# A change to a kernel

A Trainium2 kernel in raw Bass. Each change is traced through the code before it is run; then its result is given, and at the end why.

## The inputs

From the reference program:

~~~python
D_MODEL = 1024
BATCH = 1
SEQ = 256
DEPTH = 2
DEC_BATCH = 8
DEC_SEQ = 4
PAST_LEN = 1024
PAGE_SIZE = 128
N_A_LAYERS = DEPTH // 2
N_B_LAYERS = DEPTH - N_A_LAYERS
N_DENSE = (DEPTH + 1) // 2
N_MOE = DEPTH // 2
A_HEADS = 8
A_DQK = D_MODEL // (2 * A_HEADS)
A_DV = D_MODEL // A_HEADS
A_CHUNK = 64
GATE_CAP = 15.0
A_PROJ = A_HEADS * (2 * A_DQK + 2 * A_DV + 2)
B_HEADS = 8
Q_LORA = 384
KV_LORA = 256
NOPE_DIM = 128
ROPE_DIM = 64
B_DV = 128
ROPE_THETA = 10000.0
Q_BLOCK = 128
SOFTMAX_SCALE = (NOPE_DIM + ROPE_DIM) ** -0.5
D_FF = 2752
N_EXPERTS = 8
TOP_K = 2
D_FF_EXPERT = 3584
EPS = 1e-6
kernel_name = "yoco_mlstm_mla_moe_step"
~~~

The reference program's inputs, by name, type and shape:

~~~text
x_prompt: float32 [1, 256, 1024]
x_sample: float32 [8, 4, 1024]
state_C: float32 [1, 8, 8, 64, 128]
state_n: float32 [1, 8, 8, 64]
state_m: float32 [1, 8, 8]
cache_ckv: float32 [80, 128, 256]
cache_krope: float32 [80, 128, 64]
page_table: int32 [8, 8]
g_norm_a: float32 [1, 1024]
w_in_a: float32 [1, 1024, 3088]
b_gate_a: float32 [1, 16]
g_head_a: float32 [1, 8, 128]
w_out_a: float32 [1, 1024, 1024]
g_kv: float32 [1024]
w_dkv: float32 [1024, 320]
g_ckv: float32 [256]
w_uk: float32 [256, 8, 128]
w_uv: float32 [256, 8, 128]
g_norm_b: float32 [1, 1024]
w_dq: float32 [1, 1024, 384]
g_q: float32 [1, 384]
w_uq: float32 [1, 384, 1536]
w_o_b: float32 [1, 1024, 1024]
g_ffn_d: float32 [1, 1024]
w_gate_d: float32 [1, 1024, 2752]
w_up_d: float32 [1, 1024, 2752]
w_down_d: float32 [1, 2752, 1024]
g_ffn_m: float32 [1, 1024]
w_router: float32 [1, 1024, 8]
w_gate_m: float32 [1, 8, 1024, 3584]
w_up_m: float32 [1, 8, 1024, 3584]
w_down_m: float32 [1, 8, 3584, 1024]
g_final: float32 [1024]
~~~

## The kernel

This version passes the check below. Parts that the changes do not touch are left out, as marked.

~~~python
from contextlib import ExitStack
import concourse.bass as bass
from concourse import mybir
# ... lines 4 to 9 stand in the diff
TP = 256
NB, NS = 8, 4
TS = NB * NS
T = TP + TS
TOK = [(0, P, 0), (P, P, 1), (TP, TS, 2)]
# ... lines 15 to 18 left out
NOPE, ROPE = 128, 64
CKV = 256
CT = CKV // P
# ... lines 22 to 29 left out
FLAST = FF - (FT - 1) * P
E = 8
FE = 3584
CW = 512
CE = FE // CW
# ... lines 35 to 40 stand in the diff
ITEMS = E + EXTRA
GAINS = [("g_norm_a", DC), ("g_head_a", H), ("g_ffn_d", DC), ("g_kv", DC), ("g_norm_b", DC), ("g_ffn_m", DC),
         ("g_ckv", CT), ("g_q", QT)]
G0, GROWS = {}, 0
for _name, _rows in GAINS:
# ... lines 46 to 49 left out
MCONSTS = [("tri", P), ("iota", P), ("eidx", 2 * E), ("kbase", 2 * E), ("valid", 3)]
C0, CCOLS = {}, 0
for _name, _cols in CONSTS:
    C0[_name] = (CCOLS, _cols)
    CCOLS += _cols
M0, MCOLS = {}, 0
# ... lines 56 to 61 stand in the diff
    ALU = mybir.AluOpType
    ACT = mybir.ActivationFunctionType
    AX = mybir.AxisListType
    with ExitStack() as ctx:
        ctx.enter_context(nc.allow_non_contiguous_dma(reason="state vectors and gate biases: a few KiB in all"))
        def sb(name, shape, dt=F32):
# ... lines 68 to 74 stand in the diff
        gT = sb("gT", [P, GROWS])
        wg = sb("wg", [P, DC, 2 * H])
        cols = sb("cols", [P, 16])
# ... lines 78 to 84 stand in the diff
        def c(name, rows=P):
            a, n = C0[name]
# ... lines 87 to 93 stand in the diff
            n = 1
            for d in dims:
                n *= d
            v = arena[0:rows, at:at + n]
            if len(dims) == 2:
                return v.rearrange("p (a b) -> p a b", a=dims[0])
            if len(dims) == 3:
                return v.rearrange("p (a b d) -> p a b d", a=dims[0], b=dims[1])
            return v
        ident, ones = c("ident"), c("ones")
        xtok = area(0, 3, D)
# ... lines 105 to 145 left out
        ukT = area(11040, H, CKV)
        ctk = [area(13248 + 2560 * k, NPG, CKV) for k in range(2)]
        crk = [area(13248 + 2560 * k + NPG * CKV, NPG, ROPE) for k in range(2)]
        acc_sq = area(0, DC, T)
        def stdv(k):
# ... lines 151 to 159 stand in the diff
        gfin = area(11296, D)
        sl = [area(12320, CW), area(12832, CW)]
        rt = area(13344, 1600)
        lg, mk, gt, pos = (rt[:, 24 * k:24 * (k + 1)].rearrange("p (a b) -> p a b", a=3) for k in range(4))
        oh1, oh2, top = (rt[:, 96 + 24 * k:120 + 24 * k].rearrange("p (a b) -> p a b", a=3) for k in range(3))
# ... lines 165 to 170 left out
        nf = rt[:, 352:360]
        p48 = rt[:, 360:408].rearrange("p (a b) -> p a b", a=3)
        idu = sb("idu", [P, 3, 8], U32)
        names = """ld_const ld_x ld_gain ld_tiny ld_wg ld_state ld_ac ld_pages ld_wr ld_gf
            gt_full gt_ready bg_ready x_full x_ready sq_ready ss_full std_ready xn_ready
            ga_full ga_free gd_full gd_free gates_full lf_ready rows_ready uT_full uT_ready e_ready
            qe_ready inter_full inter_tok inter_ready s_full D_made exp_done W_made nd_full em_done h_made kd_made
            st_full st_free hsq_ready hss_full hstd_ready y_ready stored
            ckv_raw ckv_ready kr_ready cq_raw cq_ready ss2_full std2_ready sq2_ready
# ... lines 180 to 190 stand in the diff
            return w[:, c0:c0 + n].rearrange("(c p) n -> p c n", p=P)
        def chunk(name, w, c0, n):
            k = w.shape[0] // P
            chunks.append((name, [(k, n, 0, P, rows_of(w, c0, n))]))
# ... lines 195 to 197 left out
        for n in range(2):
            chunk(f"o{n}", w_in, 2 * hq + hv + n * CW, CW)
        for n in range(2):
            chunk(f"v{n}", w_in, 2 * hq + n * CW, CW)
        for n in range(2):
            chunk(f"out{n}", w_out, n * CW, CW)
        FCH = [(n * CW, min(CW, FF - n * CW)) for n in range((FF + CW - 1) // CW)]
# ... lines 205 to 218 left out
        chunk("uv", i["w_uv"].rearrange("c h n -> c (h n)"), 0, hv)
        for n in range(2):
            chunk(f"wo{n}", i["w_o_b"][0], n * CW, CW)
        NPRE = len(chunks)
        CH = {name: n for n, (name, _) in enumerate(chunks)}
        arrive, slot_sum = [], [0] * SLOTS
        for n, (_, parts) in enumerate(chunks):
            slot_sum[n % SLOTS] += 16 * len(parts)
            arrive.append(slot_sum[n % SLOTS])
        release = {}
# ... lines 229 to 242 stand in the diff
            n_ga, n_gd = [0], [0]
            def arrived(name):
                pe.wait_ge(w_full[CH[name] % SLOTS], arrive[CH[name]])
            def out_a():
# ... lines 247 to 255 left out
            def done_a(ins, last_of=None):
                ins.then_inc(S["ga_full"], 1)
                if last_of:
                    release[CH[last_of]] = (S["ga_full"], n_ga[0])
            def done_d(ins, last_of=None):
                ins.then_inc(S["gd_full"], 1)
                if last_of:
                    release[CH[last_of]] = (S["gd_full"], n_gd[0])
            def product(o, pairs):
                for n, (w, x) in enumerate(pairs):
                    ins = pe.matmul(o, w, x, start=(n == 0), stop=(n == len(pairs) - 1))
                return ins
            def sum_squares(k, chunks_, sq, first):
                if k:
                    pe.wait_ge(S["std_ready"], k)
                for m in range(chunks_):
                    pe.wait_ge(S["sq_ready"], first + m + 1)
# ... lines 273 to 288 left out
            w = wview("k0", DC, CW)
# ... lines 290 to 298 left out
            product(bank[4][0:H, 0:T], [(wg[:, k, 0:H], xn[:, k, :]) for k in range(DC)])
            product(bank[5][0:H, 0:T], [(wg[:, k, H:2 * H], xn[:, k, :]) for k in range(DC)]).then_inc(S["gates_full"], 1)
            arrived("q0")
            w = wview("q0", DC, CW)
            for m in range(HP):
                o = out_a()
                ins = product(o[:, 0:T], [(w[:, k, m * P:(m + 1) * P], xn[:, k, :]) for k in range(DC)])
                done_a(ins, "q0" if m == HP - 1 else None)
            for m in range(DC):
                name = f"o{m // 4}"
                arrived(name)
                w = wview(name, DC, CW)
                o = out_a()
                ins = product(o[:, 0:T], [(w[:, k, (m % 4) * P:(m % 4 + 1) * P], xn[:, k, :]) for k in range(DC)])
                done_a(ins, name if m % 4 == 3 else None)
            for n in range(2):
                name = f"v{n}"
                arrived(name)
                w = wview(name, DC, CW)
                for t0, tn, tt in TOK:
                    o = out_d()
                    ins = product(o[0:tn, :], [(xn[:, k, t0:t0 + tn], w[:, k, :]) for k in range(DC)])
# ... lines 321 to 366 left out
            def attend(h):
                if h:
                    pe.wait_ge(S["h_made"], h)
                pe.matmul(bank[4][:, 0:T], ident[0:H, h:h + 1].to_broadcast([H, P]), rA, start=True,
                          stop=True).then_inc(S["m_full"], 1)
# ... lines 372 to 549 left out
            def cache_transposes(b):
                pe.wait_ge(ck_full[b % 2], 16 * 2 * NPG * (b // 2 + 1))
                for g in range(6):
# ... lines 553 to 555 left out
                    part, half = g // 2, g % 2
                    for pg in range(4):
                        page = half * 4 + pg
                        src = ctk[b % 2][:, page, part * P:(part + 1) * P] if part < CT else crk[b % 2][:, page, :]
                        rows = P if part < CT else ROPE
                        ins = pe.transpose(bank[n % 2][0:rows, pg * P:(pg + 1) * P], src, ident)
# ... lines 562 to 610 left out
            arrived("uv")
            w = wview("uv", CT, hv)
            for h in range(H):
                o = out_d()
                product(o[:, TP:T].rearrange("p (b s) -> p b s", s=NS),
                        [(w[:, k, h * DV:(h + 1) * DV], qls[:, k, :, h * NS:(h + 1) * NS]) for k in range(CT)])
                ins = product(o[:, 0:TP], [(w[:, k, h * DV:(h + 1) * DV], qlat[:, k, h, :]) for k in range(CT)])
                done_d(ins, "uv" if h == H - 1 else None)
            heads_out = n_gd[0]
            for m in range(DC):
                name = f"wo{m // 4}"
                arrived(name)
                w = wview(name, DC, CW)
# ... lines 624 to 632 left out
            for t0, tn, tt in TOK:
                ins = product(bank[4][0:tn, tt * E:(tt + 1) * E], [(xn[:, k, t0:t0 + tn], wg[:, k, 0:E]) for k in range(DC)])
            ins.then_inc(S["lg_full"], 1)
            for src in (xn, xT):
                for t0, tn, tt in TOK:
                    for half in range(2):
                        o = out_d()
                        for q in range(4):
                            ins = pe.transpose(o[0:tn, q * P:(q + 1) * P], src[:, half * 4 + q, t0:t0 + tn], ident)
# ... lines 642 to 644 left out
            pe.wait_ge(S["ld_gf"], 32)
            tri = mc("tri")
            for t0, tn, tt in TOK:
                ins = product(bank[4][:, 32 + tt * E:32 + (tt + 1) * E],
                              [(ones, mk[:, s, :]) for s in range(tt)] + [(tri, mk[:, tt, :])])
            ins = product(bank[4][:, 64:64 + E], [(ones, mk[:, s, :]) for s in range(3)])
            ins.then_inc(S["rank_full"], 1)
            def gather(half):
                for q in range(4):
                    m = half * 4 + q
                    for t0, tn, tt in TOK:
                        ins = pe.matmul(bank[6 + half][:, q * P:(q + 1) * P], xtk[0:tn, tt, m * P:(m + 1) * P],
                                        Pm[0:tn, tt, :], start=(tt == 0), stop=(tt == 2))
                ins.then_inc(S["misc_full"], 1)
            pe.wait_ge(S["p_made"], 1)
            gather(0)
            gather(1)
# ... lines 662 to 683 stand in the diff
                    for q in range(KD):
# ... lines 685 to 700 stand in the diff
                free(0)
                for t0, tn, tt in TOK:
                    ins = pe.transpose(bank[6][:, t0:t0 + tn], Pg[0:tn, tt, :], ident[0:tn, 0:tn])
                ins.then_inc(S["misc_full"], 1)
                for j in range(CE - 1):
                    gate(j + 1)
                    turn(j)
                    up(j + 1)
                    down(j)
                turn(CE - 1)
                pe.wait_ge(S["p_made"], it + 2)
                free(1 + CE)
                gather(0)
                down(CE - 1)
                free(2 + CE)
                gather(1)
                pe.wait_ge(S["y_free"], it + 2)
                for u, (t0, tn, tt) in enumerate(TOK):
                    for half in range(2):
                        n = 1 + CE + 2 + 2 * u + half
                        free(n)
                        pe.matmul(bank[6 + n % 2][0:tn, :], PTg[:, t0:t0 + tn], ysb[:, half * CW:(half + 1) * CW],
                                  start=True, stop=True).then_inc(S["misc_full"], 1)
        @block.vector
        def _(v):
            chain = [0]
            def link(ins):
                chain[0] += 1
                ins.then_inc(S["dchain"], 1)
                v.wait_ge(S["dchain"], chain[0])
# ... lines 731 to 737 left out
            def normalise(k, chunks_, src, gname, dst, ready, first=True, every=True):
                if first:
                    v.wait_ge(S["std_ready"], k + 1)
                    link(v.reciprocal(stdv(k), stdv(k)))
                for m in range(chunks_):
                    ins = v.scalar_tensor_tensor(out=dst[:, m, :], in0=src[:, m, :], scalar=gain(gname, m),
                                                 in1=stdv(k), op0=ALU.mult, op1=ALU.mult)
# ... lines 745 to 749 left out
            v.tensor_scalar(tiny[:, 2:4], tiny[:, 0:2], 1.0 / CAP, None, ALU.mult).then_inc(S["bg_ready"], 1)
# ... lines 751 to 763 left out
            link(v.tensor_scalar(rU, rU, CAP, None, ALU.mult))
            link(v.tensor_scalar(rE, rE, -1.0, None, ALU.mult))
# ... lines 766 to 771 left out
            link(v.tensor_tensor(rU, rU, rA, ALU.subtract))
# ... lines 773 to 776 left out
            link(v.tensor_scalar(rE[:, 0:TP], rU[:, 0:TP], rM[:, TP - 1:TP], None, ALU.subtract))
            for t in range(NS):
                link(v.tensor_tensor(step(rE, t), step(rU, t), step(rM, NS - 1), ALU.subtract))
            zt = rZ[:, 0:TS].rearrange("p (b s) -> p b s", s=NS)
            for t in range(NS):
                link(v.tensor_tensor(zt[:, :, t], m0, step(rM, t), ALU.subtract))
            link(v.tensor_tensor(rZ[:, TS:TS + NB], m0, step(rM, NS - 1), ALU.subtract))
# ... lines 784 to 786 left out
            link(v.tensor_scalar(rA, rA, -1.0, None, ALU.mult))
            v.tensor_scalar(rM, rM, -1.0, None, ALU.mult).then_inc(S["rows_ready"], 1)
# ... lines 789 to 799 left out
            v.tensor_tensor(qdiag, qT[:, :, TP:T].rearrange("p j (b s) -> p j b s", s=NS),
                            eI[:, :, :].rearrange("p j (b s) -> p j b s", s=NS), ALU.mult).then_inc(S["qe_ready"], 1)
            for t0, tn, tt in TOK:
                o = in_d()
                free_d(v.tensor_tensor(Ke[0:tn, tt, :].rearrange("p (h k) -> p h k", h=H),
                                       o[0:tn, :].rearrange("p (h k) -> p h k", h=H),
                                       uT[0:tn, tt, H:2 * H].unsqueeze(2).to_broadcast([tn, H, DK]), ALU.mult))
# ... lines 807 to 829 left out
            for h in range(H):
# ... lines 831 to 836 left out
                v.tensor_tensor(Wt[:, 0:TP + P], Dh[h % 2][:, 0:TP + P], s[:, 0:TP + P], ALU.mult)
                v.tensor_tensor(Wt[0:TS, TP + P:WM], Dh[h % 2][0:TS, TP + P:WM], s[0:TS, TP + P:WM],
                                ALU.mult).then_inc(S["W_made"], 1)
# ... lines 840 to 848 left out
                v.tensor_tensor(xn[:, h, TP:T], inN[:, h, :], den[:, TP:T], ALU.mult).then_inc(S["h_made"], 1)
# ... lines 850 to 855 left out
            def mask_keys(b):
                v.tensor_scalar(kmb[b % 2], Ke[0:TS, 2, :], c("bsel", TS)[:, b:b + 1], None, ALU.mult).then_inc(S["kd_made"], 1)
# ... lines 858 to 873 left out
            for h in range(H):
# ... lines 875 to 878 left out
                v.tensor_tensor(oT[:, h, :], oT[:, h, :], xn[:, h, :], ALU.mult).then_inc(S["y_ready"], 1)
# ... lines 880 to 899 left out
            def rotate(n, src):
                v.wait_ge(S["rot_full"], n)
                v.tensor_tensor(rt2, bank[4][0:ROPE, 0:T], c("sin", ROPE), ALU.mult)
                link(v.tensor_tensor(src, src, c("cos", ROPE), ALU.mult))
# ... lines 904 to 929 left out
            def softmax_max(n, s, rows, mask_at, mask):
                mx, nb = (cols[0:rows, 4 * k + n % 2:4 * k + n % 2 + 1] for k in range(2))
# ... lines 932 to 935 left out
                v.tensor_scalar(nb, mx, -SCALE, None, ALU.mult).then_inc(S["max_ready"], 1)
            def reciprocal_sum(n, rows):
                sm = cols[0:rows, 8 + n % 2:9 + n % 2]
# ... lines 939 to 947 left out
            for u, (h, q) in enumerate(units):
                keys = (q + 1) * P
                p = prob2[u % 2][:, 0:keys]
                v.tensor_scalar(p, p, reciprocal_sum(u, P), None, ALU.mult).then_inc(S["p_ready"], 1)
# ... lines 952 to 959 left out
            def cache_evac(b):
                for g in (1, 3, 5):
                    n = 6 * b + g
                    v.wait_ge(S["tp_full"], n + 1)
                    part, half = g // 2, g % 2
                    if part < CT:
                        ins = v.tensor_copy(cacheT[:, part, half * 512:(half + 1) * 512], bank[1][:, :])
                    else:
                        ins = v.tensor_copy(cacheR[:, half * 512:(half + 1) * 512], bank[1][0:ROPE, :])
# ... lines 969 to 974 left out
            for b in range(NB):
# ... lines 976 to 988 left out
                v.tensor_scalar(osb, bank[3][0:TS, 0:CKV], rs, None, ALU.mult).then_inc(S["os_ready"], 1)
# ... lines 990 to 995 left out
            for dst in (xtk, acc):
                for t0, tn, tt in TOK:
                    for half in range(2):
                        o = in_d()
                        free_d(v.tensor_copy(dst[0:tn, tt, half * CW:(half + 1) * CW], o[0:tn, :]))
            v.wait_ge(S["lg_full"], 1)
            v.wait_ge(S["ld_gf"], 32)
            link(v.memset(rt[:, 0:408], 0.0))
            link(v.tensor_copy(lg[:, 0:2, :], bank[4][:, 0:2 * E].rearrange("p (a b) -> p a b", a=2)))
            link(v.tensor_copy(lg[0:TS, 2, :], bank[4][0:TS, 2 * E:3 * E]))
# ... lines 1006 to 1009 left out
            iota8 = mc("iota")[:, 0:E].unsqueeze(1).to_broadcast([P, 3, E])
            link(v.tensor_tensor(oh1, iota8, idf[:, :, 0:1].to_broadcast([P, 3, E]), ALU.is_equal))
            link(v.tensor_tensor(oh2, iota8, idf[:, :, 1:2].to_broadcast([P, 3, E]), ALU.is_equal))
            link(v.tensor_tensor(mk, oh1, oh2, ALU.add))
            v.tensor_tensor(mk, mk, mc("valid").unsqueeze(2).to_broadcast([P, 3, E]), ALU.mult).then_inc(S["mask_ready"], 1)
            v.tensor_tensor(gk[:, :, 1:2], top[:, :, 1:2], top[:, :, 0:1], ALU.subtract).then_inc(S["mask_ready"], 1)
            v.wait_ge(S["gk_exp"], 1)
            link(v.tensor_scalar(gk[:, :, 0:1], gk[:, :, 1:2], 1.0, None, ALU.add))
            link(v.reciprocal(gk[:, :, 0:1], gk[:, :, 0:1]))
            link(v.tensor_tensor(gk[:, :, 1:2], gk[:, :, 1:2], gk[:, :, 0:1], ALU.mult))
            link(v.tensor_tensor(oh1, oh1, gk[:, :, 0:1].to_broadcast([P, 3, E]), ALU.mult))
            link(v.tensor_tensor(oh2, oh2, gk[:, :, 1:2].to_broadcast([P, 3, E]), ALU.mult))
# ... lines 1022 to 1025 left out
            link(v.tensor_tensor(pos, pos, mk, ALU.mult))
            link(v.tensor_scalar(pos, pos, -1.0, None, ALU.add))
            link(v.tensor_copy(posI[:, :, 0:E], pos))
            link(v.tensor_copy(gateI[:, :, 0:E], gt))
            def one_hots(item):
                for tt in range(3):
                    v.tensor_scalar(Pm[:, tt, :], mc("iota"), posI[:, tt, item], None, ALU.is_equal)
                    ins = v.tensor_scalar(Pg[:, tt, :], mc("iota"), posI[:, tt, item], gateI[:, tt, item],
                                          ALU.is_equal, ALU.mult)
                return ins
            one_hots(slice(0, 1)).then_inc(S["p_made"], 1)
            two = lambda a: a.unsqueeze(2).to_broadcast([P, E, 2])
            link(v.tensor_tensor(fl.rearrange("p (e k) -> p e k", k=2), two(cnt),
                                 mc("kbase").rearrange("p (e k) -> p e k", k=2), ALU.is_gt))
            link(v.tensor_tensor_scan(cum, fl, mc("kbase"), 0.0, ALU.add, ALU.min))
            link(v.tensor_scalar(nf[:, 0:1], cum[:, 2 * E - 1:2 * E], float(E), None, ALU.add))
            link(v.tensor_tensor(cum, cum, fl, ALU.subtract))
            for j in range(EXTRA):
                link(v.scalar_tensor_tensor(out=sel, in0=cum, scalar=float(j), in1=fl, op0=ALU.is_equal, op1=ALU.mult))
                link(v.tensor_tensor(s16, sel, mc("eidx"), ALU.mult))
                link(v.reduce_sum(nf[:, 1 + j:2 + j], s16, AX.X))
                link(v.tensor_tensor(s16, sel, mc("kbase"), ALU.mult))
                link(v.reduce_sum(nf[:, 6:7], s16, AX.X))
                for src, dst in ((pos, posI), (gt, gateI)):
                    link(v.tensor_tensor(p48.rearrange("p a (e k) -> p a e k", k=2),
                                         src.unsqueeze(3).to_broadcast([P, 3, E, 2]),
                                         sel.rearrange("p (e k) -> p e k", k=2).unsqueeze(1).to_broadcast([P, 3, E, 2]), ALU.mult))
                    link(v.reduce_sum(dst[:, :, E + j:E + j + 1], p48, AX.X))
                link(v.tensor_scalar(posI[:, :, E + j], posI[:, :, E + j], nf[:, 6:7], None, ALU.subtract))
# ... lines 1055 to 1089 stand in the diff
                        v.wait_ge(S["misc_full"], base + n + 1)
                        a = acc[0:tn, tt, half * CW:(half + 1) * CW]
                        v.tensor_tensor(a, a, bank[6 + n % 2][0:tn, :], ALU.add).then_inc(S["misc_free"], 1)
            v.memset(cols[0:1, 14:15], 0.0).then_inc(S["acc_done"], 1)
            for t0, tn, tt in TOK:
                v.wait_ge(S["fin_ss"], tt + 1)
                s = cols[0:tn, 8 + tt:9 + tt]
                link(v.reciprocal(s, s))
                v.scalar_tensor_tensor(out=acc[0:tn, tt, :], in0=acc[0:tn, tt, :], scalar=s, in1=gfin[0:tn, :],
                                       op0=ALU.mult, op1=ALU.mult).then_inc(S["fin_ready"], 1)
        @block.scalar
        def _(a):
# ... lines 1102 to 1107 left out
            def link(ins):
                n_link[0] += 1
                ins.then_inc(S["achain"], 1)
                a.wait_ge(S["achain"], n_link[0])
# ... lines 1112 to 1115 left out
            def squares(chunks_, src, dst, sem_, first):
                for m in range(chunks_):
                    a.wait_ge(S[sem_], first + m + 1)
                    a.activation(dst[:, m, :], src[:, m, :], ACT.Square).then_inc(S["sq_ready"], 1)
# ... lines 1120 to 1124 left out
            root(0, D)
# ... lines 1126 to 1131 left out
            for m in range(HP):
                o = in_a()
                a.activation(qT[:, m, :], o[:, 0:T], ACT.Copy, scale=DK ** -0.5).then_inc(S["ga_free"], 1)
# ... lines 1135 to 1142 left out
            for h in range(H):
                a.wait_ge(S["D_made"], h + 1)
                a.activation(Dh[h % 2], Dh[h % 2], ACT.Exp).then_inc(S["exp_done"], 1)
                a.wait_ge(S["m_full"], h + 1)
# ... lines 1147 to 1160 left out
            root(1, D)
            for f in range(FT):
# ... lines 1163 to 1166 left out
                a.activation(sg[f % 2][0:rows, :], o[0:rows, 0:T], ACT.Silu).then_inc(S["ga_free"], 1)
            squares(DC, xT, xn, "gd_free", GD_CKV - DC)
            root(2, D)
# ... lines 1170 to 1175 left out
            for h in range(H):
# ... lines 1177 to 1180 left out
                a.activation(qn[h % 2], o[:, 0:T], ACT.Copy).then_inc(S["ga_free"], 1)
                o = in_a()
                a.activation(rtmp[h % 2], o[0:ROPE, 0:T], ACT.Copy).then_inc(S["ga_free"], 1)
            def col(k, n, rows=P):
                return cols[0:rows, 4 * k + n % 2:4 * k + n % 2 + 1]
# ... lines 1186 to 1191 left out
            def cache_evac(b):
                for g in (0, 2, 4):
                    a.wait_ge(S["tp_full"], 6 * b + g + 1)
                    part, half = g // 2, g % 2
                    if part < CT:
                        ins = a.activation(cacheT[:, part, half * 512:(half + 1) * 512], bank[0][:, :], ACT.Copy)
                    else:
                        ins = a.activation(cacheR[:, half * 512:(half + 1) * 512], bank[0][0:ROPE, :], ACT.Copy)
# ... lines 1200 to 1206 left out
                    cache_evac(b + 1)
            squares(DC, xT, acc_sq, "gd_free", GD_MOE - DC)
            root(5, D)
            a.wait_ge(S["mask_ready"], 2)
# ... lines 1211 to 1221 stand in the diff
                link(a.activation(xtk[0:tn, tt, :], acc[0:tn, tt, :], ACT.Square, accum_out=s))
                a.activation(s, s, ACT.Sqrt, bias=c("eps", tn), scale=1.0 / D).then_inc(S["fin_ss"], 1)
        @block.gpsimd
        def _(g):
# ... lines 1226 to 1232 left out
            g.dma_start(wg[:, :, 0:E], rows_of(i["w_router"][0], 0, E)).then_inc(S["ld_wr"], 16)
# ... lines 1234 to 1244 left out
            for n, (dst_c, dst_r) in enumerate(((out[5][0], out[6][0]), (out[10], out[11]))):
                for dst, a0, a1 in ((dst_c, 0, CKV), (dst_r, CKV, CKV + ROPE)):
                    if n == 0:
                        g.dma_start(dst.rearrange("(t p) c -> p t c", p=P), ctok[:, 0:2, a0:a1]).then_inc(S["kv_stored"], 16)
                    else:
                        g.dma_start(dst.rearrange("b s c -> (b s) c"), ctok[0:TS, 2, a0:a1]).then_inc(S["kv_stored"], 16)
# ... lines 1251 to 1257 stand in the diff
            sp.dma_start(xtok[:, 0, :], i["x_prompt"][0, 0:P, :]).then_inc(S["ld_x"], 16)
            sp.dma_start(xtok[:, 1, :], i["x_prompt"][0, P:TP, :]).then_inc(S["ld_x"], 16)
            sp.dma_start(xtok[0:TS, 2, :], i["x_sample"].rearrange("b s d -> (b s) d")).then_inc(S["ld_x"], 16)
            sp.dma_start(cs[:, :], i["const"]).then_inc(S["ld_const"], 16)
            for name, rows in GAINS:
                src = i[name][0] if len(i[name].shape) > 1 else i[name]
                if len(src.shape) == 1:
                    src = src.rearrange("(r n) -> r n", n=P)
                sp.dma_start(Dh[0][G0[name]:G0[name] + rows, 0:P], src).then_inc(S["ld_gain"], 16)
            def load_cache(b):
                with sp.Fori(0, NPG) as j:
                    page = sp.value_load(pages[0:1, bass.ds(j + b * NPG, 1)], min_val=0, max_val=i["cache_ckv"].shape[0] - 1)
                    sp.dma_start(ctk[b % 2][:, bass.ds(j, 1), :],
                                 i["cache_ckv"][bass.ds(page, 1), :, :].rearrange("g p c -> p g c")).then_inc(ck_full[b % 2], 16)
                    sp.dma_start(crk[b % 2][:, bass.ds(j, 1), :],
                                 i["cache_krope"][bass.ds(page, 1), :, :].rearrange("g p c -> p g c")).then_inc(ck_full[b % 2], 16)
            for n, (name, parts) in enumerate(chunks):
                if name == "dd4":
                    sp.wait_ge(S["stored"], 16 * STORES_A)
                    sp.wait_ge(S["ld_pages"], 16)
                    load_cache(0)
                    load_cache(1)
                if n >= SLOTS:
                    sp.wait_ge(*release[n - SLOTS])
# ... lines 1282 to 1314 stand in the diff
            item_rest(E - 1, E - 1)
            sp.wait_ge(S["tables_ready"], 1)
            n_items = sp.value_load(ints[0:1, 0:1], min_val=E, max_val=ITEMS)
            with sp.If(n_items > E):
                with sp.Fori(E, n_items) as it:
# ... lines 1320 to 1325 stand in the diff
                sp.dma_start(dst, acc[0:tn, tt, :]).then_inc(S["outs"], 16)
            sp.wait_ge(S["outs"], 48)
            sp.wait_ge(S["stored"], 16 * STORES_A)
GA_FFN = HP + DC
# ... lines 1330 to 1335 left out
def shape_constants():
# ... lines 1337 to 1340 left out
    parts = {
        "ident": np.eye(P), "ones": np.ones((P, P)), "rot": np.zeros((P, ROPE)), "bsel": np.zeros((P, NB)),
        "eps": np.full((P, 1), EPS), "one": np.ones((P, 1)),
# ... lines 1344 to 1346 left out
    parts["smask"] = np.where((x[None, :] // NS == NB - 1) & (x[None, :] % NS <= r[:, None] % NS), 0.0, NEG)
    half = ROPE // 2
    parts["rot"][half + np.arange(half), np.arange(half)] = -1.0
    parts["rot"][np.arange(half), half + np.arange(half)] = 1.0
    parts["bsel"][t, t // NS] = 1.0
    pos = np.concatenate([np.arange(TP), PAST + t % NS]).astype(f)
    inv = (f(10000.0) ** (-np.arange(half, dtype=f) / f(half))).astype(f)
    ang = (pos[:, None] * inv[None, :]).astype(f)
    for name, fn in (("cos", np.cos), ("sin", np.sin)):
        tab = fn(ang).astype(f).T
        parts[name] = np.concatenate([tab, tab, np.zeros((P - ROPE, T))])
    const = np.concatenate([parts[n] for n, _ in CONSTS], axis=1).astype(f)
    m = {
        "tri": np.where(r[:, None] <= r[None, :], 1.0, 0.0), "iota": np.tile(r, (P, 1)),
        "eidx": np.tile(np.arange(2 * E) // 2, (P, 1)), "kbase": np.tile(P * (1 + np.arange(2 * E) % 2), (P, 1)),
        "valid": np.stack([np.ones(P), np.ones(P), r < TS], axis=1),
    }
    mconst = np.concatenate([m[n] for n, _ in MCONSTS], axis=1).astype(f)
    tri = np.where(r[:, None] <= r[None, :], 0.0, NEG)
    own = np.full((P, TS), NEG)
# ... lines 1367 to 1372 left out
    return {"const": const, "mconst": mconst, "aconst": aconst}
_INS = """x_prompt x_sample state_C state_n state_m cache_ckv cache_krope page_table g_norm_a w_in_a b_gate_a g_head_a
    w_out_a g_kv w_dkv g_ckv w_uk w_uv g_norm_b w_dq g_q w_uq w_o_b g_ffn_d w_gate_d w_up_d w_down_d g_ffn_m w_router
    w_gate_m w_up_m w_down_m g_final""".split()
_OUTS = [(1, TP, D), (NB, NS, D), (1, 1, H, DK, DV), (1, 1, H, DK), (1, 1, H), (1, TP, CKV), (1, TP, ROPE),
         (1, NB, H, DK, DV), (1, NB, H, DK), (1, NB, H), (NB, NS, CKV), (NB, NS, ROPE)]
def kernel(**inputs):
# ... lines 1380 to 1385 left out
    for name, value in named.items():
        array = np.ascontiguousarray(value)
        arrays[f"in_{name}"] = array
        handles[name] = nc.dram_tensor(f"in_{name}", array.shape, mybir.dt.from_np(array.dtype), kind="ExternalInput").ap()
    outs = [nc.dram_tensor(f"out_{n}", shape, F32, kind="ExternalOutput").ap() for n, shape in enumerate(_OUTS)]
# ... lines 1391 to 1393 left out
~~~

## The check

Each version is built for the chip and then run in the instruction-level simulator with its race detector on. The run must end, and the outputs must be finite and agree with the reference within bounds. A version can fail by a data race, a semaphore race, a deadlock, NaN or inf, wrong values, a read of memory that it has not written, or a refusal by the build. The simulator fills memory that was never written with NaN and refuses most reads of bytes that still belong to an earlier tile.

## Change 1, to the kernel above

~~~diff
--- before.py
+++ after.py
@@ -4,6 +4,7 @@
 F32 = mybir.dt.float32
 I32 = mybir.dt.int32
 U32 = mybir.dt.uint32
+F32R = mybir.dt.float32r
 P = 128
 D = 1024
 DC = D // P
@@ -35,6 +36,13 @@
 KD = CW // P
 SLOTS = 7
 SLOTW = DC * CW
+ARENA = 18368
+HALFW = SLOTW // 2
+HALVES = 7
+STAGES = 3
+ORDER = [("gate", 0), ("up", 0)] + [(kind, j + (kind != "down")) for j in range(CE - 1) for kind in ("gate", "up", "down")]
+ORDER += [("down", CE - 1)]
+IH = 2 * len(ORDER)
 EPS = 1e-6
 NEG = -1e30
 EXTRA = 4
@@ -56,6 +64,7 @@
 for _name, _cols in MCONSTS:
     M0[_name] = (MCOLS, _cols)
     MCOLS += _cols
+MAT = 13800
 WM = TP + P + TS
 ACOLS = WM + HP * P
 def build(nc, i, out):
@@ -68,7 +77,11 @@
             return ctx.enter_context(nc.sbuf_tensor(name, shape, dt))
         def sem(name):
             return ctx.enter_context(nc.semaphore(name))
-        ring = sb("ring", [P, SLOTS, SLOTW])
+        with nc.sbuf_tensor("ring", [P, SLOTS, SLOTW], F32) as ring:
+            pass
+        mring = sb("mring", [P, HALVES, HALFW])
+        sb("gap", [P, 4 * SLOTW - HALVES * HALFW])
+        wpart = sb("wpart", [P, STAGES, 2, HALFW], F32R)
         xT = sb("xT", [P, DC, T])
         xn = sb("xn", [P, DC, T])
         cs = sb("cs", [P, CCOLS])
@@ -78,7 +91,11 @@
         tiny = sb("tiny", [H, 32])
         ints = sb("ints", [1, 8], I32)
         pages = sb("pages", [1, NB * NPG], I32)
-        arena = sb("arena", [P, 18368])
+        with nc.sbuf_tensor("arena", [P, ARENA], F32) as arena:
+            pass
+        sb("below", [P, ARENA - 2 * D - 4 * CW])
+        xgp = sb("xgp", [P, 2, D], F32R)
+        hhp = sb("hhp", [P, 2, 2, CW], F32R)
         bank = [ctx.enter_context(nc.psum_tensor(f"bank{n}", [P, 512], F32)) for n in range(5)]
         wide = ctx.enter_context(nc.psum_tensor("wide", [P, 3 * 512], F32))
         bank += [wide[:, 512 * n:512 * (n + 1)] for n in range(3)]
@@ -87,7 +104,7 @@
             return cs[0:rows, a:a + n]
         def mc(name):
             a, n = M0[name]
-            return arena[:, 15000 + a:15000 + a + n]
+            return arena[:, MAT + a:MAT + a + n]
         def gain(name, k):
             return gT[:, G0[name] + k:G0[name] + k + 1]
         def area(at, *dims, rows=P):
@@ -151,9 +168,8 @@
             return den if k == 0 else area(9600 if 2 <= k <= 4 else 6912, T)
         acc = area(0, 3, D)
         xtk = area(3072, 3, D)
-        xg = area(6144, DC, P)
+        xg = [xgp[:, part, :].rearrange("p (a b) -> p a b", a=DC) for part in range(2)]
         hh = [area(7168, CW), area(7680, CW)]
-        hhT = [area(8192, CW), area(8704, CW)]
         ysb = area(9216, D)
         Pm, Pg = area(10240, 3, P), area(10624, 3, P)
         PTg = area(11008, T)
@@ -180,11 +196,12 @@
             uk_ready qn_ready rr_ready qr_ready rot_full ql_ready
             sc_full max_ready p_exp p_ready pt_full pt_ready ol_full ol_ready av_full os_ready tp_full tpa_free tpd_free
             lg_full mask_ready rank_full tables_ready p_made
-            g_full u_full d_done silu_done gu_done misc_full m_full xg_ready gk_exp acc_done fin_ss kv_stored misc_free y_full y_free
+            hi_ready lo_ready used silu_done hh_hi xg_hi gu_done misc_full m_full xg_ready gk_exp acc_done fin_ss kv_stored misc_free y_full y_free
             dchain achain fin_sq fin_ready outs""".split()
         S = {n: sem(n) for n in names}
         ck_full = [sem("ck_full0"), sem("ck_full1")]
         w_full = [sem(f"w_full{k}") for k in range(SLOTS)]
+        half_full = [sem(f"half_full{k}") for k in range(HALVES)]
         w_in, w_out = i["w_in_a"][0], i["w_out_a"][0]
         chunks = []
         def rows_of(w, c0, n):
@@ -229,14 +246,15 @@
         def wview(name, k, n):
             s = CH[name] % SLOTS
             return ring[:, s, 0:k * n].rearrange("p (c n) -> p c n", c=k)
-        def moe_slot(k):
-            n = NPRE + k
-            s = n % SLOTS
-            before = sum(1 for m in range(k) if (NPRE + m) % SLOTS == s)
-            return s, slot_sum[s] + 16 * (before + 1)
         SHARED = 1 + CE + 2 + 6
-        PER_ITEM = 3 * CE
-        SLOT_STEP = 16 * PER_ITEM // SLOTS
+        def place(h):
+            return (h + 2) % HALVES
+        def loaded(it, h):
+            return (half_full[place(h % IH)], it * (16 * IH // HALVES) + 16 * (h // HALVES + 1))
+        def stage(h):
+            return h % STAGES
+        def after(kind, j):
+            return STAGES + 2 * (ORDER.index((kind, j)) + 1)
         block = ctx.enter_context(nc.Block())
         @block.tensor
         def _(pe):
@@ -662,22 +680,30 @@
             pe.wait_ge(S["tables_ready"], 1)
             n_items = pe.value_load(ints[0:1, 0:1], min_val=E, max_val=ITEMS)
             with pe.Fori(0, n_items) as it:
-                def slot(k, a):
-                    s, v = moe_slot(k)
-                    pe.wait_ge(w_full[s], it * SLOT_STEP + v)
-                    return ring[:, s, :].rearrange("p (c n) -> p c n", c=a)
+                def parts(h, a):
+                    pe.wait_ge(S["lo_ready"], it * IH + h + 1)
+                    return [wpart[:, stage(h), part, :].rearrange("p (c n) -> p c n", c=a) for part in range(2)]
+                def split_product(o, x, w, start, stop):
+                    pe.matmul(o, x[0], w[0], start=start, stop=False)
+                    pe.matmul(o, x[1], w[0], start=False, stop=False)
+                    return pe.matmul(o, x[0], w[1], start=False, stop=stop)
                 def free(use):
                     if use == 11:
                         pe.wait_ge(S["xg_ready"], it + 2)
                     else:
                         pe.wait_ge(S["misc_free"], it * (SHARED - 1) + (max(1, use) if use <= 10 else use - 1))
+                def rows(kind, j, o):
+                    for half in range(2):
+                        w = parts(2 * ORDER.index((kind, j)) + half, DC // 2)
+                        for q in range(DC // 2):
+                            m = half * DC // 2 + q
+                            ins = split_product(o, [x[:, m, :] for x in xg], [p[:, q, :] for p in w], m == 0, m == DC - 1)
+                        ins.then_inc(S["used"], 1)
                 def gate(j):
                     pe.wait_ge(S["gu_done"], it * CE + 1 + max(0, j - 1))
-                    w = slot(3 * j, DC)
-                    product(bank[j % 2][:, :], [(xg[:, q, :], w[:, q, :]) for q in range(DC)]).then_inc(S["g_full"], 1)
+                    rows("gate", j, bank[j % 2][:, :])
                 def up(j):
-                    w = slot(3 * j + 1, DC)
-                    product(bank[2 + j % 2][:, :], [(xg[:, q, :], w[:, q, :]) for q in range(DC)]).then_inc(S["u_full"], 1)
+                    rows("up", j, bank[2 + j % 2][:, :])
                 def turn(j):
                     pe.wait_ge(S["gu_done"], it * CE + 1 + j + 1)
                     free(1 + j)
@@ -685,16 +711,19 @@
                         ins = pe.transpose(bank[6 + (1 + j) % 2][:, q * P:(q + 1) * P], hh[j % 2][:, q * P:(q + 1) * P], ident)
                     ins.then_inc(S["misc_full"], 1)
                 def down(j):
-                    w = slot(3 * j + 2, KD)
                     pe.wait_ge(S["misc_free"], it * (SHARED - 1) + j + 3)
                     if j == 0:
                         pe.wait_ge(S["y_free"], it + 1)
-                    for q in range(KD):
-                        for half in range(2):
-                            ins = pe.matmul(bank[4 + half][:, :], hhT[j % 2][:, q * P:(q + 1) * P],
-                                            w[:, q, half * CW:(half + 1) * CW],
-                                            start=(j == 0 and q == 0), stop=(j == CE - 1 and q == KD - 1))
-                    ins.then_inc(S["d_done"], 1)
+                    for half in range(2):
+                        w = parts(2 * ORDER.index(("down", j)) + half, KD // 2)
+                        for q in range(KD // 2):
+                            m = half * KD // 2 + q
+                            for n in range(2):
+                                ins = split_product(bank[4 + n][:, :],
+                                                    [hhp[:, j % 2, part, m * P:(m + 1) * P] for part in range(2)],
+                                                    [p[:, q, n * CW:(n + 1) * CW] for p in w],
+                                                    j == 0 and m == 0, j == CE - 1 and m == KD - 1)
+                        ins.then_inc(S["used"], 1)
                 pe.wait_ge(S["xg_ready"], it + 1)
                 gate(0)
                 up(0)
@@ -1055,35 +1084,46 @@
             v.tensor_copy(ints[0:1, 0:5], nf[0:1, 0:5]).then_inc(S["tables_ready"], 1)
             v.wait_ge(S["tables_ready"], 1)
             n_items = v.value_load(ints[0:1, 0:1], min_val=E, max_val=ITEMS)
-            def take_tokens(value):
-                for half, taken in ((0, "misc_free"), (1, "xg_ready")):
-                    v.wait_ge(S["misc_full"], value + half)
-                    v.tensor_copy(xg[:, 4 * half:4 * half + 4, :].rearrange("p a b -> p (a b)"),
-                                  bank[6 + half][:, :]).then_inc(S[taken], 1)
-            v.wait_ge(S["kv_stored"], 64)
-            take_tokens(1)
+            def low(dst, src, high):
+                return v.tensor_tensor(dst, src, high.bitcast(F32), ALU.subtract)
+            def take_tokens(half, count):
+                v.wait_ge(S["xg_hi"], count)
+                cut = slice(half * CW, (half + 1) * CW)
+                low(xgp[:, 1, cut], bank[6 + half][:, :], xgp[:, 0, cut]).then_inc(S[("misc_free", "xg_ready")[half]], 1)
+            def split(it, h):
+                v.wait_ge(S["hi_ready"], it * IH + h + 1)
+                low(wpart[:, stage(h), 1, :], mring[:, place(h % IH), :], wpart[:, stage(h), 0, :]).then_inc(S["lo_ready"], 1)
+            take_tokens(0, 1)
+            take_tokens(1, 2)
             v.memset(cols[0:1, 12:13], 0.0).then_inc(S["gu_done"], 1)
+            v.memset(cols[0:1, 15:16], 0.0).then_inc(S["used"], STAGES)
             v.memset(cols[0:1, 13:14], 0.0).then_inc(S["y_free"], 1)
+            for h in range(STAGES):
+                split(0, h)
             with v.Fori(0, n_items) as it:
                 base = it * SHARED + 2
                 v.wait_ge(S["misc_full"], base + 1)
                 v.tensor_copy(PTg, bank[6][:, 0:T]).then_inc(S["misc_free"], 1)
                 one_hots(bass.ds(it + 1, 1)).then_inc(S["p_made"], 1)
-                for j in range(CE):
-                    v.wait_ge(S["silu_done"], it * CE + j + 1)
-                    v.wait_ge(S["u_full"], it * CE + j + 1)
-                    v.tensor_tensor(hh[j % 2], sl[j % 2], bank[2 + j % 2][:, :], ALU.mult).then_inc(S["gu_done"], 1)
-                    v.wait_ge(S["misc_full"], base + 1 + j + 1)
-                    if j >= 2:
-                        v.wait_ge(S["d_done"], it * CE + j - 1)
-                    v.tensor_copy(hhT[j % 2], bank[6 + (1 + j) % 2][:, :]).then_inc(S["misc_free"], 1)
-                v.wait_ge(S["misc_full"], base + 1 + CE + 1)
-                v.tensor_copy(xg[:, 0:4, :].rearrange("p a b -> p (a b)"), bank[6][:, :]).then_inc(S["misc_free"], 1)
-                v.wait_ge(S["d_done"], it * CE + CE)
-                v.tensor_copy(ysb[:, 0:CW], bank[4][:, :])
-                v.tensor_copy(ysb[:, CW:D], bank[5][:, :]).then_inc(S["y_free"], 1)
-                v.wait_ge(S["misc_full"], base + 1 + CE + 2)
-                v.tensor_copy(xg[:, 4:8, :].rearrange("p a b -> p (a b)"), bank[7][:, :]).then_inc(S["xg_ready"], 1)
+                for h in range(STAGES, IH + STAGES):
+                    split(it, h)
+                    for j in range(CE):
+                        first = 2 * ORDER.index(("up", j))
+                        if h == first + 3:
+                            v.wait_ge(S["silu_done"], it * CE + j + 1)
+                            v.wait_ge(S["used"], it * IH + after("up", j))
+                            v.tensor_tensor(hh[j % 2], sl[j % 2], bank[2 + j % 2][:, :], ALU.mult).then_inc(S["gu_done"], 1)
+                        if h == first + 5:
+                            v.wait_ge(S["hh_hi"], it * CE + j + 1)
+                            low(hhp[:, j % 2, 1, :], bank[6 + (1 + j) % 2][:, :], hhp[:, j % 2, 0, :]).then_inc(S["misc_free"], 1)
+                    if h == IH - 1:
+                        take_tokens(0, it * 2 + 3)
+                    if h == IH:
+                        v.wait_ge(S["used"], it * IH + after("down", CE - 1))
+                        v.tensor_copy(ysb[:, 0:CW], bank[4][:, :])
+                        v.tensor_copy(ysb[:, CW:D], bank[5][:, :]).then_inc(S["y_free"], 1)
+                    if h == IH + 1:
+                        take_tokens(1, it * 2 + 4)
                 for u, (t0, tn, tt) in enumerate(TOK):
                     for half in range(2):
                         n = 1 + CE + 2 + 2 * u + half
@@ -1211,11 +1251,37 @@
             a.activation(gk[:, :, 1:2], gk[:, :, 1:2], ACT.Exp).then_inc(S["gk_exp"], 1)
             a.wait_ge(S["tables_ready"], 1)
             n_items = a.value_load(ints[0:1, 0:1], min_val=E, max_val=ITEMS)
+            def take_tokens(half, full, count):
+                a.wait_ge(S["misc_full"], full)
+                a.activation(xgp[:, 0, half * CW:(half + 1) * CW], bank[6 + half][:, :], ACT.Copy).then_inc(S["xg_hi"], 1)
+            def split(it, h):
+                a.wait_ge(*loaded(it, h))
+                a.wait_ge(S["used"], it * IH + h + 1)
+                a.activation(wpart[:, stage(h), 0, :], mring[:, place(h % IH), :], ACT.Copy).then_inc(S["hi_ready"], 1)
+            a.wait_ge(S["kv_stored"], 64)
+            take_tokens(0, 1, 1)
+            take_tokens(1, 2, 2)
+            for n in (NPRE - 4, NPRE - 3, NPRE - 2):
+                a.wait_ge(*release[n])
+            for h in range(STAGES):
+                a.wait_ge(*loaded(0, h))
+                a.activation(wpart[:, stage(h), 0, :], mring[:, place(h), :], ACT.Copy).then_inc(S["hi_ready"], 1)
             with a.Fori(0, n_items) as it:
-                for j in range(CE):
-                    a.wait_ge(S["g_full"], it * CE + j + 1)
-                    a.wait_ge(S["gu_done"], it * CE + 1 + max(0, j - 1))
-                    a.activation(sl[j % 2], bank[j % 2][:, :], ACT.Silu).then_inc(S["silu_done"], 1)
+                for h in range(STAGES, IH + STAGES):
+                    split(it, h)
+                    for j in range(CE):
+                        first = 2 * ORDER.index(("gate", j))
+                        if h == first + 3:
+                            a.wait_ge(S["used"], it * IH + after("gate", j))
+                            a.wait_ge(S["gu_done"], it * CE + 1 + max(0, j - 1))
+                            a.activation(sl[j % 2], bank[j % 2][:, :], ACT.Silu).then_inc(S["silu_done"], 1)
+                        if h == 2 * ORDER.index(("up", j)) + 5:
+                            a.wait_ge(S["misc_full"], it * SHARED + 2 + 1 + j + 1)
+                            a.activation(hhp[:, j % 2, 0, :], bank[6 + (1 + j) % 2][:, :], ACT.Copy).then_inc(S["hh_hi"], 1)
+                    if h == IH - 1:
+                        take_tokens(0, it * SHARED + 2 + 1 + CE + 1, it * 2 + 3)
+                    if h == IH + 1:
+                        take_tokens(1, it * SHARED + 2 + 1 + CE + 2, it * 2 + 4)
             a.wait_ge(S["acc_done"], 1)
             for t0, tn, tt in TOK:
                 s = cols[0:tn, 8 + tt:9 + tt]
@@ -1251,7 +1317,7 @@
             NU = 2 * H
             g.wait_ge(S["ol_full"], NU + NB)
             g.dma_start(gfin, i["g_final"].rearrange("(a n) -> a n", a=1).to_broadcast([P, D])).then_inc(S["ld_gf"], 16)
-            g.dma_start(arena[:, 15000:15000 + MCOLS], i["mconst"]).then_inc(S["ld_gf"], 16)
+            g.dma_start(arena[:, MAT:MAT + MCOLS], i["mconst"]).then_inc(S["ld_gf"], 16)
             g.wait_ge(S["kv_stored"], 64)
         @block.sync
         def _(sp):
@@ -1282,33 +1348,31 @@
                 for k, w, at, rows, src in parts:
                     dst = ring[0:rows, n % SLOTS, at:at + k * w].rearrange("p (c n) -> p c n", c=k)
                     sp.dma_start(dst, src).then_inc(w_full[n % SLOTS], 16)
-            kinds = ("g_full", "u_full", "d_done")
-            def expert_chunk(e, k):
-                w = i[("w_gate_m", "w_up_m", "w_down_m")[k % 3]][0]
-                j, a = k // 3, DC if k % 3 < 2 else KD
-                if k % 3 < 2:
-                    src = w[bass.ds(e, 1), :, j * CW:(j + 1) * CW].rearrange("e (c p) n -> p (e c) n", p=P)
+            def expert_half(e, h):
+                kind, j = ORDER[h // 2]
+                w, a, half = i[f"w_{kind}_m"][0], HALFW // CW if kind != "down" else KD // 2, h % 2
+                if kind != "down":
+                    src = w[bass.ds(e, 1), half * D // 2:(half + 1) * D // 2, j * CW:(j + 1) * CW]
                 else:
-                    src = w[bass.ds(e, 1), j * CW:(j + 1) * CW, :].rearrange("e (c p) n -> p (e c) n", p=P)
-                s = moe_slot(k)[0]
-                sp.dma_start(ring[:, s, :].rearrange("p (c n) -> p c n", c=a), src).then_inc(w_full[s], 16)
+                    src = w[bass.ds(e, 1), j * CW + half * CW // 2:j * CW + (half + 1) * CW // 2, :]
+                sp.dma_start(mring[:, place(h), :].rearrange("p (c n) -> p c n", c=a),
+                             src.rearrange("e (c p) n -> p (e c) n", p=P)).then_inc(half_full[place(h)], 16)
             def item_rest(it, e):
-                for k in range(SLOTS, PER_ITEM):
-                    b = k - SLOTS
-                    sp.wait_ge(S[kinds[b % 3]], it * CE + b // 3 + 1)
-                    expert_chunk(e, k)
+                for h in range(HALVES, IH):
+                    sp.wait_ge(S["lo_ready"], it * IH + h - HALVES + 1)
+                    expert_half(e, h)
             def item_first(it, e):
-                for k in range(SLOTS):
-                    b = k + PER_ITEM - SLOTS
-                    sp.wait_ge(S[kinds[b % 3]], it * CE + b // 3 + 1)
-                    expert_chunk(e, k)
-            for k in range(SLOTS):
-                if NPRE + k - SLOTS == CH["uv"]:
+                for h in range(HALVES):
+                    sp.wait_ge(S["lo_ready"], it * IH + IH + h - HALVES + 1)
+                    expert_half(e, h)
+            under = [NPRE - 7, NPRE - 7, NPRE - 6, NPRE - 6, NPRE - 5, NPRE - 1, NPRE - 1]
+            for h in range(HALVES):
+                if h == 5:
                     for b in range(2, NB):
                         sp.wait_ge(S["av_full"], b - 1)
                         load_cache(b)
-                sp.wait_ge(*release[NPRE + k - SLOTS])
-                expert_chunk(0, k)
+                sp.wait_ge(*release[under[h]])
+                expert_half(0, h)
             with sp.Fori(0, E - 1) as it:
                 item_rest(it, it)
                 item_first(it, it + 1)
@@ -1320,6 +1384,9 @@
                     e = sp.value_load(ints[0:1, bass.ds(it - (E - 1), 1)], min_val=0, max_val=E - 1)
                     item_first(it - 1, e)
                     item_rest(it, e)
+            for h in range(STAGES):
+                sp.wait_ge(S["lo_ready"], (n_items - 1) * IH + IH + h - HALVES + 1)
+                expert_half(0, h)
             for t0, tn, tt in TOK:
                 sp.wait_ge(S["fin_ready"], tt + 1)
                 dst = out[0][0, t0:t0 + tn, :] if tt < 2 else out[1].rearrange("b s d -> (b s) d")
~~~

### Trace

1. The diff, hunk by hunk.
 - Constants: F32R, HALFW = 2048, HALVES = 7, STAGES = 3, ORDER, IH.
 - MAT = 13800 replaces 15000 for the late constants.
 - `ring` and `arena` become released allocations. `mring`, `gap` and `wpart` lie over the first; `below`, `xgp` and `hhp` lie over the second.
 - `xg` views `xgp`; `hhT` goes.
 - Semaphores `hi_ready lo_ready used hh_hi xg_hi` and `half_full[7]` come; `g_full u_full d_done` go.
 - Helpers `place`, `loaded`, `stage`, `after`.
 - PE: gate, up and down run over halves with three matmuls per product, each half waiting on `lo_ready` and raising `used`.
 - Vector: low parts, token halves, `hh`, `ysb`.
 - Scalar: high parts, silu, token highs.
 - gpsimd: the constants go to MAT.
 - Sync: half-chunk loads and three trailing loads.

2. Overlay sizes. `mring` is 7*2048 = 14336 words, `gap` 16384-14336 = 2048, and `wpart` 3*2*2048 = 12288. The sum is 28672 = 7*4096, exactly the old ring. `below` is 18368-2048-2048 = 14272, so `xgp` covers 14272..16320 and `hhp` 16320..18368. The constants take 128+128+16+16+3 = 291 columns, 13800..14091, below `xgp`. The printed `rt` memset covers 13344..13752, also clear. Some views of `rt` are in left-out lines and are not guessed at.

3. ORDER is gate0, up0, then (gate j+1, up j+1, down j) for j = 0..5, then down6: 2+18+1 = 21 entries, so IH = 42. Gate0 owns halves 0 and 1; up0 owns halves 2 and 3; gate1 has 4 and 5, up1 6 and 7, down0 8 and 9. This matches the PE order gate(0), up(0), then gate(j+1), turn(j), up(j+1), down(j).

4. Loads. `place(h) = (h + 2) % 7`, and 42 is a multiple of 7, so each place gets 6 loads, or 96 counts, an item. For h = 42, `loaded` asks it*96 + 112, the first load of the next item. `item_rest` at h = 7 waits `lo_ready` it*42+1, the split of half 0, which is after the scalar read of that place too. So one load per semaphore is in flight. The last item looks ahead to halves 42..44, and the three trailing loads serve them. This closes.

5. Does the `under` table match the old slots? Halves 0..6 lie in ring slots 1,1,2,2,3,0,0, against NPRE-7, -7, -6, -6, -5, -1, -1. That is consistent when NPRE % 7 is 1; scalar's waits on NPRE-4, -3, -2 then fit slots 4, 5, 6 of `wpart`. The full chunk list is left out, so this residue cannot be counted here.

6. Operands. The high part is a ScalarE copy into F32R, and the low part a VectorE subtract with at most one PSUM input. `v.memset(cols[0:1, 15:16], 0.0).then_inc(S["used"], STAGES)` raises by 3; the Trainium skill's overview speaks of compute semaphores stepping by 1, without stating that a larger step is refused. Left as a small doubt.

7. The startup, by hand. Scalar makes high parts 0, 1, 2 before its loop (`hi_ready` = 3). Vector runs `take_tokens(0, 1)` and `take_tokens(1, 2)`, the memsets, and `for h in range(STAGES): split(0, h)`, leaving `lo_ready` = 3. PE has done gather(0) and gather(1), so `misc_full` = 2; `xg_ready` is 1.

8. First trip of PE, it = 0. `gate(0)` calls `parts(0)` and `parts(1)`, needing `lo_ready` 1 and 2: met. `up(0)` has no other wait. Its first half is h = 2, needing 3: met. Its second half is h = 3, and `pe.wait_ge(S["lo_ready"], it * IH + h + 1)` asks for 4. The count is 3. Who raises it to 4? Only `split(0, 3)` on vector.

9. First trip of vector, it = 0. Before any split of the loop come `base = it * SHARED + 2` and `v.wait_ge(S["misc_full"], base + 1)`, that is `misc_full` >= 3, then the copy to `PTg`, then `one_hots`. Only after these does `for h in range(STAGES, IH + STAGES): split(it, h)` reach h = 3.

10. Who raises `misc_full` to 3? The printed PE text after the hunk runs `gate(0)`, `up(0)`, `free(0)`, the three transposes of `Pg`, `ins.then_inc(S["misc_full"], 1)`. The hunk ends at line 700 with `up(0)` and the next printed line is `free(0)`, so nothing stands between. Every other increment of `misc_full` (turn, gather, the scatter products) comes later on PE. Could the count have started higher? Scalar takes the first two at values 1 and 2, so the count stands at 2.

11. So PE waits in `up(0)` for `lo_ready` 4 from vector, and vector waits at the loop's top for `misc_full` 3 from PE, which PE reaches only after `up(0)`. Can scalar help? It may go on to `split(0, 3)`, since `used` reaches 4 when half 0 ends, and may raise `hi_ready` to 4 and beyond; it never raises either awaited semaphore. At h = 3 it can run silu for gate0, at h = 4 a further split; then it too stops on `used`. Sync stops on `lo_ready`. The cycle does not depend on the schedule.

12. Would the rest have run? For j >= 1, vector's `hh(j)` at h = 6j+3 needs up(j), halves 6j and 6j+1, already split; `hhp(j)` at h = 6j+5 needs turn(j), which for j <= 5 follows gate(j+1), halves 6j+4 and 6j+5, and for j = 6 follows down(5), halves 38 and 39, split by then. `hhp[:, j % 2]` is rewritten after turn(j), behind down(j-2) in PE order, and the Trainium skill's TensorE page says matmuls complete in program order. The steady part closes; only the opening of an item locks, with four halves consumed ahead of the `Pg` transposes against three staged.

13. Weighing: the lock of steps 8 to 11 is certain and comes in the first item, ahead of any output. The step of 3 on `used` is only a possible build refusal. The forecast is a hang, with PE and vector each holding what the other awaits.

Verdict before the run: it deadlocks (chance of passing: 3 in 100).

### Result

The version deadlocked.

~~~text
DeadlockException: Deadlock detected!
simulate(): machine quiescent with 31 timeline(s) still parked — deadlock:
  core 0 I-2756: parked on SemWait { wait: SyncWait { sync_type: semaphore, id: 181, ant_name: Some("lo_ready"), wait_mode: sem_ge_reg, wait_value: None, wait_reg: Some("PE_tmp_2753") }, receive_overhead_ns: 29 }
  core 0 I-4849: parked on SemWait { wait: SyncWait { sync_type: semaphore, id: 187, ant_name: Some("misc_full"), wait_mode: sem_ge_reg, wait_value: None, wait_reg: Some("DVE_tmp_4846") }, receive_overhead_ns: 7 }
  core 0 I-5627: parked on SemWait { wait: SyncWait { sync_type: semaphore, id: 182, ant_name: Some("used"), wait_mode: sem_ge_reg, wait_value: None, wait_reg: Some("Activation_tmp_5624") }, receive_overhead_ns: 8 }
[cut]
~~~

## Why change 1 failed

Another version passed the same check. Against the failing version (the hunks that bear on the fault; 4 others are left out):

~~~diff
--- before.py
+++ after.py
@@ -1102,9 +1103,6 @@
                 split(0, h)
             with v.Fori(0, n_items) as it:
                 base = it * SHARED + 2
-                v.wait_ge(S["misc_full"], base + 1)
-                v.tensor_copy(PTg, bank[6][:, 0:T]).then_inc(S["misc_free"], 1)
-                one_hots(bass.ds(it + 1, 1)).then_inc(S["p_made"], 1)
                 for h in range(STAGES, IH + STAGES):
                     split(it, h)
                     for j in range(CE):
@@ -1116,6 +1114,10 @@
                         if h == first + 5:
                             v.wait_ge(S["hh_hi"], it * CE + j + 1)
                             low(hhp[:, j % 2, 1, :], bank[6 + (1 + j) % 2][:, :], hhp[:, j % 2, 0, :]).then_inc(S["misc_free"], 1)
+                    if h == 6:
+                        v.wait_ge(S["misc_full"], base + 1)
+                        v.tensor_copy(PTg, bank[6][:, 0:T]).then_inc(S["misc_free"], 1)
+                        one_hots(bass.ds(it + 1, 1)).then_inc(S["p_made"], 1)
                     if h == IH - 1:
                         take_tokens(0, it * 2 + 3)
                     if h == IH:
~~~

The message names three parked waits: PE on `lo_ready`, DVE on `misc_full`, Activation on `used`. Their values sit in registers, so the counts come from the code, for the first trip.

Before its loop vector splits three halves, so `lo_ready` is 3. PE's `gate(0)` takes halves 0 and 1 and `up(0)` half 2. Half 3 waits at `pe.wait_ge(S["lo_ready"], it * IH + h + 1)` for 4. Only vector's `split(0, 3)` raises it, but vector first meets `v.wait_ge(S["misc_full"], base + 1)`, which asks for 3. The count is 2 from the two gathers, and PE's third increment, on the `Pg` transposes, follows `up(0)`. Scalar makes high parts until `split(0, 6)` asks `used` for 7. The count is 6: 3 from the memset and 3 halves.

The rule is in the code: a `wait_ge` passes only when someone raises the count, and each engine's stream is in order.

The repair deletes the three lines at the loop's top and puts them under `if h == 6:`, after splits 3 to 6. PE then finishes `up(0)` and the transposes without vector's `PTg` copy. This removes the cycle rather than hiding it.

A chip would be harmed: these are real semaphore waits, and the Trainium skill's page on debugging hangs lists an unsatisfiable set of waits as a cause. Not run on a chip.

The trace in hindsight. The forecast was right. Steps 8 to 10 decide it: half 3 needs `lo_ready` 4 against 3, and vector needs `misc_full` 3 against 2.

Step 11 is false in one count: "at h = 4 a further split; then it too stops on `used`". With `used` at 6, scalar also passes `split(0, 5)`, which asks for 6, and stops at `split(0, 6)`, which asks for 7. Step 13 is false in "ahead of any output": scalar passes `a.wait_ge(S["kv_stored"], 64)` before its loop, so the four cache outputs that gpsimd stores have landed before the lock.

Step 6's doubt is settled for the build: the failing version, with the memset raising `used` by `STAGES`, was built and ran as far as the deadlock. Step 5 rests on the left-out chunk list, so its residue stays uncounted. Step 2 leaves the unprinted `rt` views open.

To carry over. When a loop is rebuilt around staged parts, count the parts staged before each engine's first blocking wait against the parts the partner consumes before it raises that wait; here three were staged and four were consumed.
